# A change to a kernel

A Trainium2 kernel in Tile for eight cores. Each change is traced through the code before it is run; then its result is given, and at the end why.

## The inputs

From the reference program:

~~~python
D_MODEL = 2048
BATCH = 1
SEQ = 256
DEPTH = 2
N_A = DEPTH // 2
N_B = DEPTH - N_A
A_HEADS = 16
Q_LORA = 512
KV_LORA = 512
NOPE_DIM = 128
ROPE_DIM = 64
V_DIM = 128
ROPE_THETA = 10000.0
B_HEADS = 16
B_HEAD_DIM = 128
D_FF = 4 * D_MODEL
Q_BLOCK = 128
NORM_EPS = 1e-6
kernel_name = "yoco_mla_stickbreaking_trunk"
_drawn_inputs = setup_float32
def setup_float32(seed: int = 0) -> dict:
    key = jax.random.key(0)
    ks = jax.random.split(key, 24)
    f32 = jnp.float32
    def w(k, shape, fan_in):
        return jax.random.normal(k, shape, f32) * (fan_in ** -0.5)
    def gain(k, shape):
        return 1.0 + 0.05 * jax.random.normal(k, shape, f32)
    return {
        "x": jax.random.normal(ks[0], (BATCH, SEQ, D_MODEL), f32),
        "a_pre_g": gain(ks[1], (N_A, D_MODEL)),
        "a_post_g": gain(ks[2], (N_A, D_MODEL)),
        "a_w_dq_dkv": w(ks[3], (N_A, D_MODEL, Q_LORA + KV_LORA + ROPE_DIM), D_MODEL),
        "a_q_norm_g": gain(ks[4], (N_A, Q_LORA)),
        "a_kv_norm_g": gain(ks[5], (N_A, KV_LORA)),
        "a_w_uq": w(ks[6], (N_A, Q_LORA, A_HEADS * (NOPE_DIM + ROPE_DIM)), Q_LORA),
        "a_w_ukv": w(ks[7], (N_A, KV_LORA, A_HEADS * (NOPE_DIM + V_DIM)), KV_LORA),
        "a_w_o": w(ks[8], (N_A, A_HEADS * V_DIM, D_MODEL), A_HEADS * V_DIM),
        "kv_norm_g": gain(ks[9], (D_MODEL,)),
        "w_kv_shared": w(ks[10], (D_MODEL, 2 * B_HEADS * B_HEAD_DIM), D_MODEL),
        "b_pre_g": gain(ks[11], (N_B, D_MODEL)),
        "b_post_g": gain(ks[12], (N_B, D_MODEL)),
        "b_w_q": w(ks[13], (N_B, D_MODEL, B_HEADS * B_HEAD_DIM), D_MODEL),
        "b_w_o": w(ks[14], (N_B, B_HEADS * B_HEAD_DIM, D_MODEL), B_HEADS * B_HEAD_DIM),
        "mlp_pre_g": gain(ks[15], (DEPTH, D_MODEL)),
        "mlp_post_g": gain(ks[16], (DEPTH, D_MODEL)),
        "mlp_w_up": w(ks[17], (DEPTH, D_MODEL, D_FF), D_MODEL),
        "mlp_w_down": w(ks[18], (DEPTH, D_FF, D_MODEL), D_FF),
    }
def setup_float32(seed=0):
    import zlib
    import numpy as np
    out = dict(_drawn_inputs(seed))
    spreads = {}
    factors = {'b_pre_g': 6.251}
    for name, (base, spread) in spreads.items():
        noise = np.random.default_rng([zlib.crc32(name.encode()), seed]).standard_normal(out[name].shape)
        drawn = base * np.exp(spread * noise) if base else spread * noise
        out[name] = __import__('jax').numpy.asarray(drawn.astype(out[name].dtype))
    for name, factor in factors.items():
        out[name] = (out[name] * factor).astype(out[name].dtype)
    return out
def setup_inputs():
    return {k: jnp.asarray(v).astype(jnp.bfloat16) for k, v in setup_float32(0).items()}
~~~

## The kernel

This version passes the check below.

~~~python
import numpy as np
import ml_dtypes
import concourse.bass as bass
import concourse.tile as tile
from concourse import mybir
BF = mybir.dt.bfloat16
F32 = mybir.dt.float32
ACT = mybir.ActivationFunctionType
ALU = mybir.AluOpType
AX = mybir.AxisListType
ALL8 = ("core_a", "core_b", "hbm")
EPS = 1e-6
D = 2048
NC_ = 16
NEG = -1.0e30
def input_shard_spec():
    return {
        "a_pre_g": (None, ALL8),
        "a_w_dq_dkv": (None, ALL8, None),
        "a_w_uq": (None, None, ALL8),
        "a_w_ukv": (None, None, ALL8),
        "a_w_o": (None, ALL8, None),
        "b_w_q": (None, None, ALL8),
        "b_w_o": (None, ALL8, None),
        "mlp_w_up": (None, None, ALL8),
        "mlp_w_down": (None, ALL8, None),
    }
def _tables():
    p = np.arange(128)
    ident = np.eye(128, dtype=np.float32)
    ones = np.ones((128, 128), np.float32)
    causal_kq = np.where(p[:, None] > p[None, :], NEG, 0.0)
    causal_qk = np.where(p[None, :] > p[:, None], NEG, 0.0)
    strict_kq = np.where(p[:, None] >= p[None, :], NEG, 0.0)
    sel = (p[:, None] % 16 == np.arange(16)[None, :]).astype(np.float32)
    own = (p[:, None] // 8 == np.arange(16)[None, :]).astype(np.float32)
    tb = np.concatenate([ident, ones, causal_kq, causal_qk, strict_kq, sel, own], axis=1).astype(ml_dtypes.bfloat16)
    pos = np.arange(256, dtype=np.float32)
    inv = (10000.0 ** (-np.arange(0, 64, 2, dtype=np.float32) / 64)).astype(np.float32)
    ang = (pos[:, None] * inv[None, :]).astype(np.float32)
    c, s = np.cos(ang).T, np.sin(ang).T
    cos = np.concatenate([c, c, c, c], axis=0)
    sin = np.concatenate([-s, s, -s, s], axis=0)
    suffix = np.where(p[:, None] > p[None, :], -1.0, 0.0)
    tf = np.concatenate([cos, sin, suffix], axis=1).astype(np.float32)
    rope = np.stack([cos[0:64], sin[0:64]], axis=0).reshape(2, 64, 2, 8, 16)
    rope = rope.transpose(3, 1, 2, 0, 4).reshape(512, 64).astype(np.float32)
    return tb, tf, rope
class _Pinned:
    def __init__(self, tc, eng):
        self.tc, self.eng, self.last, self.on = tc, eng, None, False
    def __getattr__(self, name):
        f = getattr(self.eng, name)
        def call(*a, **k):
            i = f(*a, **k)
            if self.on and self.last is not None:
                self.tc.add_manual_dep(i.ins, self.last.ins.name,
                                       mybir.DependencyInfo(mybir.DependencyClass.NoSync, mybir.DependencyReason.DATA),
                                       reason="issue order")
            if hasattr(i, "ins"):
                self.last = i
            return i
        return call
def kernel(tc, ins, outs):
    nc = tc.nc
    ins = {k: v[:] for k, v in ins.items()}
    out = outs[0][0]
    V, A, T, P, SY = _Pinned(tc, nc.vector), _Pinned(tc, nc.scalar), nc.tensor, nc.gpsimd, nc.sync
    def pinned(fn, *a):
        V.on = A.on = True
        r = fn(*a)
        V.on = A.on = False
        return r
    tb_np, tf_np, to_np = _tables()
    to_d = nc.inline_tensor(to_np, name="tbl_o")
    tb_d = nc.inline_tensor(tb_np, name="tbl_b")
    tf_d = nc.inline_tensor(tf_np, name="tbl_f")
    pid = SY.partition_id()
    import contextlib
    es = contextlib.ExitStack()
    with es:
        cst = es.enter_context(tc.sbuf_pool(name="cst", bufs=1))
        wk = es.enter_context(tc.sbuf_pool(name="wk", bufs=2))
        wp = es.enter_context(tc.sbuf_pool(name="wp", bufs=8))
        ea_es = contextlib.ExitStack()
        ea = ea_es.enter_context(tc.sbuf_pool(name="ea", bufs=1))
        pb = es.enter_context(tc.psum_pool(name="pb", bufs=6))
        py = es.enter_context(tc.psum_pool(name="py", bufs=1))
        def ps(dt=F32, cols=512):
            return pb.tile([128, cols], dt, tag="big", name="psb")
        def w_(shape, dt, tag, bufs=None):
            return wk.tile(shape, dt, tag=tag, name=tag, **({"bufs": bufs} if bufs else {}))
        A.preload_act_table_set("natural_log_exp_and_others")
        recent = []
        win = [3]
        def ld(dst, src):
            i = SY.dma_start(out=dst, in_=src)
            window = win[0]
            if len(recent) >= window:
                tc.add_manual_dep(i.ins, recent[-window].ins.name,
                                  mybir.DependencyInfo(mybir.DependencyClass.Sync, mybir.DependencyReason.DATA),
                                  reason="load window")
            recent.append(i)
        def ldw(dst, src, n):
            m = dst.shape[1] // n
            for i in range(n):
                ld(dst[:, m * i:m * i + m], src[:, m * i:m * i + m])
        rows = lambda ap: ap.rearrange("(c p) -> c p", p=128)
        kpf = lambda ap: ap.rearrange("(c p) f -> p c f", p=128)
        x2 = ins["x"][0]
        dq = ins["a_w_dq_dkv"][0]
        tb = cst.tile([128, tb_np.shape[1]], BF, name="tb")
        ident, ones, m_kq, m_qk, m_st, sel, own = (
            tb[:, 0:128], tb[:, 128:256], tb[:, 256:384], tb[:, 384:512], tb[:, 512:640], tb[:, 640:656], tb[:, 656:672])
        g0r = ea.tile([10, 128], BF, name="g0r")
        g1r = ea.tile([128, 128], BF, name="g1r")
        A.dma_start(out=tb[:], in_=tb_d[:, :])
        A.dma_start(out=g0r[0:2, :], in_=rows(ins["a_pre_g"].flatten()))
        tf = cst.tile([128, 640], F32, name="tf")
        cosT, sinT, sufF = tf[:, 0:256], tf[:, 256:512], tf[:, 512:640]
        cf = cst.tile([128, 3, 128], F32, name="cf")
        nonesF, onesF, identF = cf[:, 0, :], cf[:, 1, :], cf[:, 2, :]
        jk = ea.tile([128, 128], BF, name="jk")
        P.memset(jk[:], 0.25)
        P.memset(nonesF, -1.0)
        P.memset(onesF, 1.0)
        xs = [ea.tile([128, 256], BF, name=f"x{h}") for h in range(2)]
        wd = ea.tile([128, 2, 1088], BF, name="wd")
        xo = ea.tile([32, D], BF, name="xo")
        for h in range(2):
            ld(xs[h][:], x2[128 * h:128 * h + 128, bass.ds(pid * 256, 256)])
        for j in range(2):
            ld(wd[:, j, :], dq[128 * j:128 * j + 128, :])
        for h in range(2):
            ld(xo[16 * h:16 * h + 16, :], x2[bass.ds(pid * 16 + 128 * h, 16), :])
        ropeO = ea.tile([64, 2, 2, 16], F32, name="ropeO")
        ld(ropeO[:].rearrange("p h e t -> p (h e t)"), to_d[bass.ds(pid * 64, 64), :])
        wuq = ea.tile([128, 4, 384], BF, name="wuq")
        ld(wuq[:], kpf(ins["a_w_uq"][0]))
        wukv = ea.tile([128, 4, 2, 256], BF, name="wukv")
        ldw(wukv[:].rearrange("p c h f -> p c (h f)"), kpf(ins["a_w_ukv"][0]), 2)
        ld(tf[:, 0:512], tf_d[:, 0:512])
        A.dma_start(out=g0r[2:6, :], in_=rows(ins["a_q_norm_g"].flatten()))
        A.dma_start(out=g0r[6:10, :], in_=rows(ins["a_kv_norm_g"].flatten()))
        P.dma_start(out=g1r[0:16, :], in_=rows(ins["a_post_g"].flatten()))
        P.dma_start(out=g1r[16:48, :], in_=rows(ins["mlp_pre_g"].flatten()))
        P.dma_start(out=g1r[48:80, :], in_=rows(ins["mlp_post_g"].flatten()))
        P.dma_start(out=g1r[80:96, :], in_=rows(ins["kv_norm_g"].flatten()))
        P.dma_start(out=g1r[96:112, :], in_=rows(ins["b_pre_g"].flatten()))
        P.dma_start(out=g1r[112:128, :], in_=rows(ins["b_post_g"].flatten()))
        wo = [None, None]
        def load_wo(i, pool):
            wo[i] = pool.tile([128, 2, D], BF, name=f"wo{i}")
            src = (ins["a_w_o"] if i == 0 else ins["b_w_o"])[0]
            for j in range(2):
                for k in range(2):
                    ld(wo[i][:, k, 1024 * j:1024 * j + 1024], src[128 * k:128 * k + 128, 1024 * j:1024 * j + 1024])
        load_wo(0, ea)
        ld(sufF, tf_d[:, 512:640])
        up, dn = [[], []], [[], []]
        def load_mlp(l, extra=(), mid=None):
            extra = list(extra)
            for i in range(4):
                t = extra.pop(0) if extra else wp.tile([128, 4096], BF, tag="mw", name=f"up{l}{i}")
                tv = t[:].rearrange("p (c f) -> p c f", c=16)
                ldw(tv, kpf(ins["mlp_w_up"][l][:, 256 * i:256 * i + 256]), 4)
                up[l].append(tv)
            if mid:
                mid()
            for i in range(4):
                t = extra.pop(0) if extra else wp.tile([128, 4096], BF, tag="mw", name=f"dn{l}{i}")
                dn[l].append(t[:].rearrange("p (k f) -> p k f", k=2))
            for j in range(2):
                for i in range(4):
                    src = ins["mlp_w_down"][l][256 * i:256 * i + 256, :].rearrange("(k p) f -> p k f", p=128)
                    for k in range(2):
                        ld(dn[l][i][:, k, 1024 * j:1024 * j + 1024], src[:, k, 1024 * j:1024 * j + 1024])
        load_mlp(0, mid=lambda: win.__setitem__(0, 4))
        lat = [cst.tile([128, 8, 144], BF, name=f"lat{h}") for h in range(2)]
        rsb = [[cst.tile([128, 1024], BF, name=f"rs{h}{j}") for j in range(2)] for h in range(2)]
        agb = [cst.tile([128, 8, 256], BF, name=f"ag{h}") for h in range(2)]
        sgb = [cst.tile([128, 8, 16], F32, name=f"sg{h}") for h in range(2)]
        fin = agb
        hres = [cst.tile([128, 16, 16], F32, name=f"h{h}") for h in range(2)]
        hgn = [cst.tile([128, 16, 16], F32, name=f"hg{h}") for h in range(2)]
        epsc = cst.tile([128, 1], F32, name="epsc")
        V.memset(epsc[:], EPS)
        kr = cst.tile([128, 2, 256], BF, name="kr")
        V.memset(kr[:], 0.0)
        g = cst.tile([128, 152], F32, name="g")
        gg = cst.tile([128, 4, 16], F32, name="gg")
        xT = [ea.tile([128, 2, 128], BF, name=f"xT{h}") for h in range(2)]
        evx = ea.tile([128, 2, 16], F32, name="evx")
        rx = ea.tile([128, 2, 16], F32, name="rx")
        wqr = ea.tile([128, 4, 2, 64], BF, name="wqr")
        wqx = ea.tile([128, 4, 2, 64], BF, name="wqx")
        qT = cst.tile([128, 2, 256], BF, name="qT")
        qr = cst.tile([128, 256], BF, name="qr")
        kT = cst.tile([128, 2, 256], BF, name="kT")
        vt = [cst.tile([128, 2, 128], BF, name=f"v{h}") for h in range(2)]
        oT = [cst.tile([128, 2, 128], BF, name=f"oT{h}") for h in range(2)]
        ev2 = [cst.tile([128, 16], F32, name=f"ev2{h}") for h in range(2)]
        hid = [cst.tile([128, 8, 128], BF, name=f"hid{h}") for h in range(2)]
        shared = [t[:] for t in lat + rsb[0] + rsb[1] + agb + sgb]
        cc = es.enter_context(tc.collective(replica_groups=[list(range(8))], shared_outs=shared, sems=38))
        slot = iter(cc.sems)
        def send(dst, src, **pat):
            s = next(slot)
            inc = cc.remote_dma_broadcast_einops(dst, src, remote_sem=s, **pat)
            cc.wait_inc(s, inc, acquire=[dst])
        es.enter_context(tc.manual_schedule(engines={mybir.EngineType.PE, mybir.EngineType.SP}))
        gv = lambda i: g[:, 16 * i:16 * i + 16]
        g_apost, g_mpre, g_mpost, g_kvn, g_bpre, g_bpost = (
            gv(0), [gv(1), gv(2)], [gv(3), gv(4)], gv(5), gv(6), gv(7))
        g_apre, g_lat = g[:, 128:130], g[:, 130:138]
        def bct(ap, n=16):
            return ap.unsqueeze(2).to_broadcast([128, ap.shape[1], n])
        def b1(ap, n=2):
            return ap.unsqueeze(1).to_broadcast([128, n, ap.shape[1]])
        def rstd(dst, src, scale, shape, bias=None):
            ln = w_(shape, F32, "ln")
            A.activation(ln[:], src, ACT.Ln, scale=scale, bias=bias[:] if bias is not None else 0.0)
            A.activation(dst, ln[:], ACT.Exp, scale=-0.5)
        ab = lambda ap, a=2: ap.rearrange("p (a b) -> p a b", a=a)
        fl = lambda ap: ap.rearrange("p a b -> p (a b)")
        def e_(shape, dt, tag):
            return ea.tile(shape, dt, tag=tag, name=tag)
        def spin(n):
            pj = ps()
            for _ in range(n):
                T.matmul(pj[:, 0:128], lhsT=jk[:], rhs=jk[:], start=True, stop=True)
        def gains0():
            pg = ps(BF, 32)
            T.transpose(pg[:, 0:10], g0r[:], ident[0:10, 0:10])
            V.tensor_copy(g[:, 128:138], pg[:, 0:10])
        def gains1():
            pg = ps(BF, 128)
            T.transpose(pg[:], g1r[:], ident)
            V.tensor_copy(g[:, 0:128], pg[:])
            V.tensor_tensor(gg[:, 0, :], g_apost, g_mpre[0], ALU.mult)
            V.tensor_tensor(gg[:, 1, :], g_bpost, g_mpre[1], ALU.mult)
        def x_tr(h):
            p_ = ps(BF, 256)
            for j in range(2):
                T.transpose(p_[:, 128 * j:128 * j + 128], xs[h][:, 128 * j:128 * j + 128], ident)
            V.tensor_tensor(xT[h][:], ab(p_[:]), bct(g_apre, 128), ALU.mult)
        def latent(h):
            ls = e_([128, 1088], BF, f"ls{h}")
            pp = [ps() for _ in range(3)]
            for i, (c0, c1) in enumerate(((0, 512), (512, 1024), (1024, 1088))):
                for j in range(2):
                    T.matmul(pp[i][:, 0:c1 - c0], lhsT=xT[h][:, j, :], rhs=wd[:, j, c0:c1], start=j == 0, stop=j == 1)
                if i == 1:
                    V.tensor_copy(ls[:, c0:c1], pp[i][:, 0:c1 - c0])
                else:
                    A.activation(ls[:, c0:c1], pp[i][:, 0:c1 - c0], ACT.Copy)
            a2a = dict(rearrange="R (S t) f -> S (R t) f", sizes={"t": 16})
            send(rsb[h][0][:], ls[:, 0:1024], **a2a)
            send(rsb[h][1][:, 0:64], ls[:, 1024:1088], **a2a)
        def x_stat():
            pst = py.tile([128, 32], F32, tag="st", name="pst")
            for h in range(2):
                sq = w_([128, 16, 16], BF, "sq")
                A.activation(sq[:], hres[h][:], ACT.Square)
                for c in range(16):
                    T.matmul(pst[:, 16 * h:16 * h + 16], lhsT=ones, rhs=sq[:, c, :], start=c == 0, stop=c == 15)
            vx = e_([128, 2, 16], F32, "vx")
            V.tensor_scalar(fl(vx[:]), pst[:], 1.0 / D, EPS, ALU.mult, ALU.add)
            V.tensor_scalar(fl(evx[:]), fl(vx[:]), EPS, None, ALU.mult)
            rstd(fl(rx[:]), fl(vx[:]), 1.0, [128, 32])
        def lat_post(h):
            pyl = py.tile([128, 16, 16], F32, tag="y", name="pyt")
            for c in range(8):
                T.matmul(pyl[:, c, :], lhsT=rsb[h][0][:, 128 * c:128 * c + 128], rhs=sel, start=True, stop=True)
            sq = e_([128, 8, 16], BF, f"sql{h}")
            A.activation(sq[:], pyl[:, 0:8, :], ACT.Square)
            t1 = e_([128, 8, 16], F32, f"t1l{h}")
            V.tensor_tensor(t1[:], pyl[:, 0:8, :], bct(g_lat), ALU.mult)
            T.matmul(pyl[0:64, 8, :], lhsT=rsb[h][1][:, 0:64], rhs=sel, start=True, stop=True)
            lb = e_([128, 9, 16], BF, f"lb{h}")
            kw = e_([64, 2, 16], F32, f"kw{h}")
            V.tensor_tensor(kw[:, 0, :], pyl[0:64, 8, :], rx[0:64, h, :], ALU.mult)
            V.tensor_copy(kw[0:32, 1, :], kw[32:64, 0, :])
            V.tensor_copy(kw[32:64, 1, :], kw[0:32, 0, :])
            V.tensor_tensor(kw[:], kw[:], ropeO[:, h], ALU.mult)
            V.tensor_tensor(lb[0:64, 8, :], kw[:, 0, :], kw[:, 1, :], ALU.add)
            V.tensor_copy(lb[64:128, 8, :], lb[0:64, 8, :])
            yield
            pst = py.tile([128, 32], F32, tag="st", name="pst")
            for j in range(2):
                for c in range(4):
                    T.matmul(pst[:, 16 * j:16 * j + 16], lhsT=ones, rhs=sq[:, 4 * j + c, :], start=c == 0, stop=c == 3)
            ms = e_([128, 2, 16], F32, f"msl{h}")
            V.scalar_tensor_tensor(ms[:], ab(pst[:]), 1.0 / 512, b1(evx[:, h, :]), ALU.mult, ALU.add)
            sc = e_([128, 2, 16], F32, f"scl{h}")
            rstd(fl(sc[:]), fl(ms[:]), 1.0, [128, 32])
            V.tensor_tensor(lb[:, 0:8, :].rearrange("p (j c) t -> p j c t", j=2), t1[:].rearrange("p (j c) t -> p j c t", j=2),
                            sc[:].unsqueeze(2).to_broadcast([128, 2, 4, 16]), ALU.mult)
            send(lat[h][:], fl(lb[:]), repeat="R p f -> S p R f")
        def prep_uq():
            w4 = wuq[:].rearrange("p c (h f) -> p c h f", h=2)
            V.tensor_copy(wqr[:], w4[:, :, :, 128:192])
            V.tensor_copy(wqx[:, :, :, 0:32], w4[:, :, :, 160:192])
            V.tensor_copy(wqx[:, :, :, 32:64], w4[:, :, :, 128:160])
        def prep_xo():
            po = ps(BF, 512)
            for c in range(16):
                T.transpose(po[:, 32 * c:32 * c + 32], xo[:, 128 * c:128 * c + 128], ident[0:32, 0:32])
            pv = po[:].rearrange("p (c h t) -> p c h t", c=16, h=2)
            for h in range(2):
                V.tensor_copy(hres[h][:], pv[:, :, h, :])
        def prep_hg():
            for h in range(2):
                P.tensor_tensor(hgn[h][:], hres[h][:], bct(g_mpre[0]), ALU.mult)
        def qkv_a(h):
            tk = slice(128 * h, 128 * h + 128)
            lv4 = lat[h][:].rearrange("p r (c t) -> p r c t", c=9)
            lr = lambda c: lv4[:, :, c, :]
            pq = ps()
            for j in range(2):
                for c in range(4):
                    T.matmul(r8(pq[:, 128 * j:128 * j + 128]), lhsT=wuq[:, c, 192 * j:192 * j + 128], rhs=lr(c), start=c == 0, stop=c == 3)
            A.activation(qT[:, :, tk], ab(pq[:, 0:256]), ACT.Copy)
            pr = ps()
            for j, w in enumerate((wqr, wqx)):
                for c in range(4):
                    T.matmul(r8(pr[:, 128 * j:128 * j + 128]), lhsT=fl(w[:, c, :, :]), rhs=lr(c), start=c == 0, stop=c == 3)
            for j in range(2):
                q = slice(64 * j, 64 * j + 64)
                P.tensor_copy(r8(kr[q, j, tk]), lv4[q, :, 8, :])
            cs = e_([128, 2, 128], F32, f"csq{h}")
            V.tensor_tensor(cs[:, 0, :], cosT[:, tk], pr[:, 0:128], ALU.mult)
            V.tensor_tensor(cs[:, 1, :], sinT[:, tk], pr[:, 128:256], ALU.mult)
            V.tensor_tensor(qr[:, tk], cs[:, 0, :], cs[:, 1, :], ALU.add)
            yield
            pk = ps()
            for j in range(2):
                for c in range(4):
                    T.matmul(r8(pk[:, 128 * j:128 * j + 128]), lhsT=wukv[:, c, j, 0:128], rhs=lr(4 + c), start=c == 0, stop=c == 3)
            lv = e_([128, 4, 128], BF, f"lv{h}")
            P.tensor_copy(lv[:].rearrange("p c (r t) -> p r c t", r=8), lv4[:, :, 4:8, :])
            V.tensor_copy(kT[:, :, tk], ab(pk[:, 0:256]))
            yield
            pv = ps()
            for c in range(4):
                T.matmul(pv[:, 0:256], lhsT=lv[:, c, :], rhs=wukv[:, c, :, 128:256], start=c == 0, stop=c == 3)
            A.activation(fl(vt[h][:]), pv[:, 0:256], ACT.Copy)
        def attn_a(h):
            tk = slice(128 * h, 128 * h + 128)
            nk = h + 1
            pS, pT = ps(), ps()
            for j in range(2):
                o = pS[:, 256 * j:256 * j + 128 * nk]
                T.matmul(o, lhsT=qT[:, j, tk], rhs=kT[:, j, 0:128 * nk], start=True, stop=False)
                T.matmul(o, lhsT=qr[:, tk], rhs=kr[:, j, 0:128 * nk], start=False, stop=False)
                T.matmul(pS[:, 256 * j + 128 * h:256 * j + 128 * h + 128], lhsT=ident, rhs=m_qk, start=False, stop=True)
            nm = w_([128, 2], F32, "nm")
            V.tensor_reduce(nm[:], ab(pS[:])[:, :, 0:128 * nk], AX.X, ALU.max, negate=True)
            dm = w_([128, 2, 128], BF, "dm")
            for j in range(2):
                V.tensor_scalar(dm[:, j, :], ident, nm[:, j:j + 1], None, ALU.mult)
            yield
            for kb in range(nk):
                ks = slice(128 * kb, 128 * kb + 128)
                for j in range(2):
                    o = pT[:, 256 * kb + 128 * j:256 * kb + 128 * j + 128]
                    T.matmul(o, lhsT=kT[:, j, ks], rhs=qT[:, j, tk], start=True, stop=False)
                    T.matmul(o, lhsT=kr[:, j, ks], rhs=qr[:, tk], start=False, stop=False)
                    if kb == h:
                        T.matmul(o, lhsT=ident, rhs=m_kq, start=False, stop=False)
                    T.matmul(o, lhsT=ones, rhs=dm[:, j, :], start=False, stop=True)
            pt = w_([128, 512], BF, "pt")
            A.activation(pt[:, 0:256 * nk], pT[:, 0:256 * nk], ACT.Exp, scale=192.0 ** -0.5)
            yield
            po = ps()
            for kb in range(nk):
                T.matmul(po[:, 256:512], lhsT=ones, rhs=pt[:, 256 * kb:256 * kb + 256], start=kb == 0, stop=kb == nk - 1)
            for j in range(2):
                for kb in range(nk):
                    T.matmul(po[:, 128 * j:128 * j + 128], lhsT=vt[kb][:, j, :],
                             rhs=pt[:, 256 * kb + 128 * j:256 * kb + 128 * j + 128], start=kb == 0, stop=kb == nk - 1)
            rs = w_([128, 256], F32, "rsum", 1)
            ln = w_([128, 256], F32, "lsum", 1)
            A.activation(ln[:], po[:, 256:512], ACT.Ln)
            A.activation(rs[:], ln[:], ACT.Exp, scale=-1.0)
            V.tensor_tensor(fl(oT[h][:]), po[:, 0:256], rs[:], ALU.mult)
        def evac_send(h, prods):
            for j in range(2):
                sb = w_([128, 1024], BF, "send", 4)
                pp = [ps(), ps()]
                yield from prods[j](pp)
                A.activation(sb[:, 0:512], pp[0][:], ACT.Copy)
                V.tensor_copy(sb[:, 512:1024], pp[1][:])
                send(rsb[h][j][:], sb[:], rearrange="R (S t) f -> S (R t) f", sizes={"t": 16})
                yield
        def evac_send4(h, prods):
            for j in range(2):
                sb = w_([128, 1024], BF, "send", 4)
                pp = [ps(), ps()]
                gen = prods[j](pp, True)
                for gi in range(2):
                    o = 512 * gi
                    for _ in range(2):
                        next(gen, None)
                    A.activation(sb[:, o:o + 512], pp[gi][:], ACT.Copy)
                    send(rsb[h][j][:, o:o + 512], sb[:, o:o + 512], rearrange="R (S t) f -> S (R t) f", sizes={"t": 16})
                    yield
        def wo_(i, h):
            def mk(pi):
                def mm(pp):
                    for gi in range(2):
                        c0 = 1024 * pi + 512 * gi
                        for j in range(2):
                            T.matmul(pp[gi][:], lhsT=oT[h][:, j, :], rhs=wo[i][:, j, c0:c0 + 512], start=j == 0, stop=j == 1)
                    return iter(())
                return mm
            return evac_send(h, [mk(pi) for pi in range(2)])
        def stat_mm(sq):
            pst = py.tile([128, 32], F32, tag="st", name="pst")[:, 0:16]
            for c in range(16):
                T.matmul(pst, lhsT=ones, rhs=sq[:, c, :], start=c == 0, stop=c == 15)
            return pst
        def post(h, gcrit, gpost, gnext2, mlp, mode):
            pyt = py.tile([128, 16, 16], F32, tag="y", name="pyt")
            sq = w_([128, 16, 16], BF, "sq")
            t1 = w_([128, 16, 16], F32, "t1")
            pst = py.tile([128, 32], F32, tag="st", name="pst")[:, 0:16]
            def part_sum(j):
                for c in range(8 * j, 8 * j + 8):
                    T.matmul(pst, lhsT=ones, rhs=sq[:, c, :], start=c == 0, stop=c == 15)
            for j in range(2):
                cs = slice(8 * j, 8 * j + 8)
                for c in range(8 * j, 8 * j + 8):
                    T.matmul(pyt[:, c, :], lhsT=rsb[h][j][:, 128 * (c % 8):128 * (c % 8) + 128], rhs=sel, start=True, stop=True)
                if j == 1:
                    part_sum(0)
                A.activation(sq[:, cs, :], pyt[:, cs, :], ACT.Square)
                V.tensor_tensor(t1[:, cs, :], pyt[:, cs, :], bct(gcrit[:, cs]), ALU.mult)
                yield
            part_sum(1)
            r = w_([128, 16], F32, "r")
            if mlp:
                ms = w_([128, 16], F32, "msp")
                V.scalar_tensor_tensor(ms[:], pst, 1.0 / D, ev2[h][:], ALU.mult, ALU.add)
                rstd(r[:], ms[:], 1.0, [128, 16])
            else:
                rstd(r[:], pst, 1.0 / D, [128, 16], epsc)
            rb = b1(r[:], 16)
            V.tensor_tensor(t1[:], t1[:], rb, ALU.mult)
            hb = w_([128, 256], BF, "hb")
            hb3 = hb[:].rearrange("p (c t) -> p c t", c=16)
            V.tensor_tensor(hb3, t1[:], hgn[h][:] if mode == "mlp" else hres[h][:], ALU.add)
            send(agb[h][:], hb[:], repeat="R p f -> S p R f")
            if mode == "mlp":
                t2 = w_([128, 16, 16], F32, "t2")
                V.on = True
                V.tensor_tensor(t2[:], pyt[:], bct(gpost), ALU.mult)
                V.tensor_tensor(t2[:], t2[:], rb, ALU.mult)
                V.tensor_tensor(hres[h][:], t2[:], hres[h][:], ALU.add)
                V.on = False
            else:
                V.tensor_tensor(hres[h][:], t1[:], hres[h][:], ALU.add)
            sq2 = w_([128, 16, 16], BF, "sq")
            A.activation(sq2[:], hres[h][:], ACT.Square)
            yield
            pst2 = stat_mm(sq2)
            if mode == "mlp":
                v = w_([128, 16], F32, "v")
                V.tensor_scalar(v[:], pst2, 1.0 / D, EPS, ALU.mult, ALU.add)
                V.scalar_tensor_tensor(ev2[h][:], v[:], EPS, v[:], ALU.mult, ALU.mult)
            else:
                sr = w_([128, 16], F32, "sr")
                rstd(sr[:], pst2, 1.0 / D, [128, 16], epsc)
                send(sgb[h][:], sr[:], repeat="R p f -> S p R f")
                V.tensor_tensor(hgn[h][:], hres[h][:], bct(gnext2), ALU.mult)
        hTs, evc = [None, None], [None, None]
        def fin_prep(h):
            hp = hgn[h][:].rearrange("p a b -> p (a b)")
            V.tensor_copy(hp.rearrange("p (e t c) -> p c e t", e=2, c=8), hres[h][:].rearrange("p (c e) t -> p c e t", e=2))
            yield
            pf = ps(F32, 256)
            for e in range(2):
                T.matmul(pf[:, 128 * e:128 * e + 128], lhsT=hp[:, 128 * e:128 * e + 128], rhs=identF, start=True, stop=True)
            hTs[h] = w_([128, 256], F32, "hT")
            V.tensor_copy(hTs[h][:], pf[:])
            evc[h] = w_([128, 1], F32, "evc")
            tmp = w_([128, 16], F32, "v")
            V.scalar_tensor_tensor(tmp[:], ev2[h][:], 1.0, own, ALU.mult, ALU.mult, accum_out=evc[h][:])
        def fin_(h, g_, splits):
            pyt = py.tile([128, 16, 16], F32, tag="y", name="pyt")
            pst = py.tile([128, 32], F32, tag="st", name="pst")[:, 0:16]
            sq = w_([128, 16, 16], BF, "sq")
            t1 = w_([128, 256], F32, "t1")
            t1v = t1[:].rearrange("p (e t c) -> p c e t", e=2, c=8)
            c0 = 0
            for c1 in splits:
                for c in range(c0, c1):
                    T.matmul(pyt[:, c, :], lhsT=rsb[h][c // 8][:, 128 * (c % 8):128 * (c % 8) + 128], rhs=sel, start=True, stop=True)
                A.activation(sq[:, c0:c1, :], pyt[:, c0:c1, :], ACT.Square)
                V.tensor_tensor(t1v[:, c0 // 2:c1 // 2], pyt[:, c0:c1, :].rearrange("p (c e) t -> p c e t", e=2),
                                bct(g_[:, c0:c1]).rearrange("p (c e) t -> p c e t", e=2), ALU.mult)
                yield
                for c in range(c0, c1):
                    T.matmul(pst, lhsT=ones, rhs=sq[:, c, :], start=c == 0, stop=c == 15)
                c0 = c1
            pf = ps(F32, 256)
            for e in range(2):
                T.matmul(pf[:, 128 * e:128 * e + 128], lhsT=t1[:, 128 * e:128 * e + 128], rhs=identF, start=True, stop=True)
            tmp = w_([128, 16], F32, "v")
            vc = w_([128, 1], F32, "vc")
            V.scalar_tensor_tensor(tmp[:], pst, 1.0 / D, own, ALU.mult, ALU.mult, accum_out=vc[:])
            lc, rc = w_([128, 1], F32, "lc"), w_([128, 1], F32, "rc")
            A.activation(lc[:], vc[:], ACT.Ln, bias=evc[h][:])
            A.activation(rc[:], lc[:], ACT.Exp, scale=-0.5)
            fs = w_([128, 256], BF, "fs")
            V.scalar_tensor_tensor(fs[:], pf[:], rc[:], hTs[h][:], ALU.mult, ALU.add)
            dst = out[128 * h:128 * h + 128, :].rearrange("(r t) (c f) -> (t c) r f", t=16, f=256)
            n = 64 if h == 0 else 32
            for k in range(128 // n):
                q = slice(n * k, n * k + n)
                send(fin[h][q], fs[q, :], repeat="R p f -> S p R f")
                (SY if k % 2 == 0 else A).dma_start(out=dst[q], in_=fin[h][q])
        def hsrc(h, c):
            return agb[h][:].rearrange("p r (c t) -> p r c t", c=16)[:, :, c, :]
        def r8(ap):
            return ap.rearrange("p (r t) -> p r t", r=8)
        def up_(l, h):
            for q in range(2):
                p_ = ps()
                for j in range(4):
                    n = 4 * q + j
                    for c in range(16):
                        T.matmul(r8(p_[:, 128 * j:128 * j + 128]),
                                 lhsT=up[l][n // 2][:, c, 128 * (n % 2):128 * (n % 2) + 128], rhs=hsrc(h, c),
                                 start=c == 0, stop=c == 15)
                        if c == 7:
                            yield
                    if j == 3:
                        rl = w_([128, 512], F32, "rl")
                        A.activation(rl[:], p_[:], ACT.Relu)
                        V.tensor_tensor(fl(hid[h][:, 4 * q:4 * q + 4, :]), rl[:], p_[:], ALU.mult)
                    yield
        def down_(l, h, last=False):
            def mk(pi):
                def mm(pp, by_group=False):
                    order = [(0, 0), (1, 0), (0, 1), (1, 1)] if pi == 0 and not by_group else [(0, 0), (0, 1), (1, 0), (1, 1)]
                    for n, (gi, kh) in enumerate(order):
                        c0 = 1024 * pi + 512 * gi
                        for k in range(4 * kh, 4 * kh + 4):
                            T.matmul(pp[gi][:], lhsT=hid[h][:, k, :], rhs=dn[l][k // 2][:, k % 2, c0:c0 + 512],
                                     start=k == 0, stop=k == 7)
                        if n < 3 or by_group:
                            yield
                return mm
            return (evac_send4 if last else evac_send)(h, [mk(pi) for pi in range(2)])
        def prep_b():
            for c in range(16):
                V.on = A.on = True
                V.tensor_scalar(wq[:, c, :], wq[:, c, :], g_bpre[:, c:c + 1], 128.0 ** -0.5, ALU.mult, ALU.mult)
                V.tensor_scalar(wkv[:, c, :, :], wkv[:, c, :, :], g_kvn[:, c:c + 1], None, ALU.mult)
                V.on = A.on = False
                yield
        def qkv_b(h):
            tk = slice(128 * h, 128 * h + 128)
            sb = b1(sgb[h][:].rearrange("p r t -> p (r t)"))
            p1 = ps()
            specs = [(0, wq, None, 0), (1, wq, None, 1), (2, wkv, 0, 0), (3, wkv, 0, 1), (0, wkv, 1, 0), (1, wkv, 1, 1)]
            for n, (i, w, sec, hd) in enumerate(specs):
                if n == 4:
                    p2 = ps()
                p_ = p1 if n < 4 else p2
                for c in range(16):
                    l = w[:, c, 128 * hd:128 * hd + 128] if sec is None else w[:, c, sec, 128 * hd:128 * hd + 128]
                    T.matmul(r8(p_[:, 128 * i:128 * i + 128]), lhsT=l, rhs=hsrc(h, c), start=c == 0, stop=c == 15)
                    if c == 7:
                        yield
                if n == 3:
                    V.tensor_tensor(qT[:, :, tk], ab(p1[:, 0:256]), sb, ALU.mult)
                    V.tensor_tensor(kT[:, :, tk], ab(p1[:, 256:512]), sb, ALU.mult)
                yield
            vT = w_([128, 2, 128], BF, "vT")
            V.tensor_tensor(vT[:], ab(p2[:, 0:256]), sb, ALU.mult)
            yield
            p3 = ps(BF, 256)
            for j in range(2):
                T.transpose(p3[:, 128 * j:128 * j + 128], vT[:, j, :], ident)
            A.activation(fl(vt[h][:]), p3[:], ACT.Copy)
        def attn_b(h):
            tk = slice(128 * h, 128 * h + 128)
            nk = h + 1
            W = 256 * nk
            pz = ps()
            for kb in range(nk):
                for j in range(2):
                    o = pz[:, 256 * kb + 128 * j:256 * kb + 128 * j + 128]
                    T.matmul(o, lhsT=kT[:, j, 128 * kb:128 * kb + 128], rhs=qT[:, j, tk], start=True, stop=kb != h)
                    if kb == h:
                        T.matmul(o, lhsT=ident, rhs=m_st, start=False, stop=True)
            z = pz[:, 0:W]
            az = w_([128, 512], F32, "az", 1)
            A.activation(az[:, 0:W], z, ACT.Abs)
            A.activation(az[:, 0:W], az[:, 0:W], ACT.Exp, scale=-1.0)
            A.activation(az[:, 0:W], az[:, 0:W], ACT.Ln, bias=1.0)
            sp = w_([128, 512], F32, "sp", 1)
            V.scalar_tensor_tensor(sp[:, 0:W], z, 0.0, az[:, 0:W], ALU.max, ALU.add)
            zl = w_([128, 512], F32, "zl", 1)
            V.scalar_tensor_tensor(zl[:, 0:W], z, 0.0, az[:, 0:W], ALU.min, ALU.subtract)
            yield
            pu = ps()
            for kb in range(nk):
                o = pu[:, 256 * kb:256 * kb + 256]
                T.matmul(o, lhsT=sufF, rhs=sp[:, 256 * kb:256 * kb + 256], start=True, stop=kb == nk - 1)
                if kb < nk - 1:
                    T.matmul(o, lhsT=nonesF, rhs=sp[:, 256:512], start=False, stop=True)
            V.tensor_tensor(zl[:, 0:W], zl[:, 0:W], pu[:, 0:W], ALU.add)
            pt = w_([128, 512], BF, "pt")
            A.activation(pt[:, 0:W], zl[:, 0:W], ACT.Exp)
            yield
            po = ps()
            for j in range(2):
                for kb in range(nk):
                    T.matmul(po[:, 128 * j:128 * j + 128], lhsT=vt[kb][:, j, :],
                             rhs=pt[:, 256 * kb + 128 * j:256 * kb + 128 * j + 128], start=kb == 0, stop=kb == nk - 1)
            V.tensor_copy(fl(oT[h][:]), po[:, 0:256])
        def run(*gs):
            for q in gs:
                for _ in q:
                    pass
        def step(q, n=1):
            for _ in range(n):
                next(q, None)
        def weave(main, at):
            k = 0
            for _ in main:
                for q in at.get(k, ()):
                    next(q, None)
                k += 1
        def every(bg, n, m, at=None):
            t = {k: list(v) for k, v in (at or {}).items()}
            for k in range(0, m, n):
                t.setdefault(k, []).append(bg)
            return t
        V.tensor_copy(identF, ident)
        spin(28)
        gains0()
        x_tr(0)
        x_tr(1)
        latent(0)
        latent(1)
        prep_xo()
        x_stat()
        prep_uq()
        gains1()
        prep_hg()
        spin(16)
        lp = [lat_post(h) for h in range(2)]
        step(lp[0])
        run(lp[0])
        step(lp[1])
        run(lp[1])
        spin(24)
        qa = [qkv_a(h) for h in range(2)]
        aa = [attn_a(h) for h in range(2)]
        step(qa[0], 2)
        step(aa[0])
        run(qa[0])
        step(qa[1])
        step(aa[0])
        step(qa[1])
        run(aa[0])
        run(qa[1])
        run(wo_(0, 0))
        mkpost = lambda l, h: post(h, gg[:, l, :], g_apost if l == 0 else g_bpost, None, False, "mlp")
        p0, p1 = mkpost(0, 0), mkpost(0, 1)
        step(aa[1])
        step(aa[1])
        step(p0)
        run(aa[1])
        step(p0)
        step(p0)
        run(wo_(0, 1))
        run(p0)
        step(p1)
        spin(20)
        step(p1)
        u = up_(0, 0)
        step(u, 2)
        step(p1)
        ea_es.close()
        la = es.enter_context(tc.sbuf_pool(name="la", bufs=1, reuse_waits="tile"))
        wq = la.tile([128, 16, 256], BF, name="wq")
        wkv = la.tile([128, 16, 2, 256], BF, name="wkv")
        bq = kpf(ins["b_w_q"][0])
        bkv = [kpf(ins["w_kv_shared"][:, bass.ds(pid * 256 + 2048 * j, 256)]) for j in range(2)]
        for m in range(4):
            cs = slice(4 * m, 4 * m + 4)
            ld(wq[:, cs], bq[:, cs])
            for j in range(2):
                ld(wkv[:, cs, j, :], bkv[j][:, cs])
        load_wo(1, la)
        weave(u, {8: [p1]})
        load_mlp(1, [la.tile([128, 4096], BF, name=f"mwx{i}") for i in range(3)])
        pbg = prep_b()
        run(up_(0, 1), p1)
        weave(down_(0, 0), {k: [pbg] for k in range(8)})
        q0 = post(0, g_mpost[0], g_mpost[0], g_mpre[1], True, "b")
        weave(down_(0, 1), {0: [pbg], 1: [pbg, pbg], 2: [q0], 3: [q0, pbg], 4: [q0, pbg], 5: [pbg], 6: [q0, pbg], 7: [pbg]})
        run(pbg)
        q1 = post(1, g_mpost[0], g_mpost[0], g_mpre[1], True, "b")
        k0, k1 = qkv_b(0), qkv_b(1)
        ab0, ab1 = attn_b(0), attn_b(1)
        step(k0, 3)
        step(q1)
        step(k0, 2)
        step(q1)
        step(k0, 1)
        step(q1)
        step(k0, 4)
        step(ab0)
        step(k0, 2)
        step(ab0)
        run(k0)
        step(q1)
        step(k1, 2)
        run(ab0, q1)
        run(wo_(1, 0))
        p0 = mkpost(1, 0)
        step(k1, 5)
        step(p0)
        step(k1, 1)
        step(p0)
        step(k1, 1)
        step(p0)
        step(ab1)
        run(k1)
        u = up_(1, 0)
        step(u, 2)
        step(ab1)
        step(u, 2)
        step(p0)
        run(ab1)
        step(u, 2)
        run(wo_(1, 1))
        p1 = mkpost(1, 1)
        weave(u, {4: [p1], 5: [p1], 7: [p1]})
        weave(down_(1, 0), {3: [p1], 4: [p1]})
        f0 = fin_(0, g_mpost[1], (8, 16))
        fp = [fin_prep(h) for h in range(2)]
        weave(up_(1, 1), {0: [fp[0]], 1: [fp[0]], 3: [f0], 5: [f0], 7: [f0], 9: [fp[1]], 11: [fp[1]]})
        run(*fp, f0)
        run(down_(1, 1, True))
        run(fin_(1, g_mpost[1], (8, 12, 16)))
~~~

## The check

Each version is built for the chip and then run in the instruction-level simulator with its race detector on. The run must end, and the outputs must be finite and agree with the reference within bounds. A version can fail by a data race, a semaphore race, a deadlock, NaN or inf, wrong values, a read of memory that it has not written, or a refusal by the build. The simulator fills memory that was never written with NaN and refuses most reads of bytes that still belong to an earlier tile. Tile gives a tile its slot at its first write; tiles of one tag take their slots in the order in which the code first writes them, while other ready work may be reordered; a deadlock over slots is found when the kernel is built. The race detector takes semaphore waits and drains, with what follows from them, as order. Queue order serves between TensorE's matmuls and transposes, except in the row-tile case below; on another engine it does not order a compute instruction's write after an earlier compute instruction's read, whatever the distance. It also counts as data races, when nothing orders them, two engines on one PSUM bank and 32-partition quadrant, reads included; two matmuls from different row tiles of one tiling mode into one bank and quadrant; and two Pool instructions in which different Q7 cores both read or both write the same 16 partitions, the cores being counted from each operand's start partition. A wait on an engine's compute instruction covers its earlier compute instructions. Most reads of SBUF or PSUM bytes last written under another tensor's name are refused, padding included.

## Change 1, to the kernel above

~~~diff
--- before.py
+++ after.py
@@ -93,13 +93,16 @@
         A.preload_act_table_set("natural_log_exp_and_others")
         recent = []
         win = [3]
+        sync = mybir.DependencyInfo(mybir.DependencyClass.Sync, mybir.DependencyReason.DATA)
+        gate = [None]
         def ld(dst, src):
             i = SY.dma_start(out=dst, in_=src)
+            if gate[0] is not None:
+                tc.add_manual_dep(i.ins, gate[0].ins.name, sync, reason="load gate")
+                gate[0] = None
             window = win[0]
             if len(recent) >= window:
-                tc.add_manual_dep(i.ins, recent[-window].ins.name,
-                                  mybir.DependencyInfo(mybir.DependencyClass.Sync, mybir.DependencyReason.DATA),
-                                  reason="load window")
+                tc.add_manual_dep(i.ins, recent[-window].ins.name, sync, reason="load window")
             recent.append(i)
         def ldw(dst, src, n):
             m = dst.shape[1] // n
@@ -129,17 +132,20 @@
         xo = ea.tile([32, D], BF, name="xo")
         for h in range(2):
             ld(xs[h][:], x2[128 * h:128 * h + 128, bass.ds(pid * 256, 256)])
+        for h in range(2):
+            ld(xo[16 * h:16 * h + 16, :], x2[bass.ds(pid * 16 + 128 * h, 16), :])
         for j in range(2):
             ld(wd[:, j, :], dq[128 * j:128 * j + 128, :])
-        for h in range(2):
-            ld(xo[16 * h:16 * h + 16, :], x2[bass.ds(pid * 16 + 128 * h, 16), :])
         ropeO = ea.tile([64, 2, 2, 16], F32, name="ropeO")
+        wuq = ea.tile([128, 4, 384], BF, name="wuq")
+        wukv = ea.tile([128, 4, 2, 256], BF, name="wukv")
+        ldw(wuq[:], kpf(ins["a_w_uq"][0]), 2)
         ld(ropeO[:].rearrange("p h e t -> p (h e t)"), to_d[bass.ds(pid * 64, 64), :])
-        wuq = ea.tile([128, 4, 384], BF, name="wuq")
-        ld(wuq[:], kpf(ins["a_w_uq"][0]))
-        wukv = ea.tile([128, 4, 2, 256], BF, name="wukv")
-        ldw(wukv[:].rearrange("p c h f -> p c (h f)"), kpf(ins["a_w_ukv"][0]), 2)
-        ld(tf[:, 0:512], tf_d[:, 0:512])
+        def load_att():
+            ldw(wukv[:].rearrange("p c h f -> p c (h f)"), kpf(ins["a_w_ukv"][0]), 2)
+            ld(tf[:, 0:512], tf_d[:, 0:512])
+            load_wo(0, ea)
+            load_up(0, (0, 1))
         A.dma_start(out=g0r[2:6, :], in_=rows(ins["a_q_norm_g"].flatten()))
         A.dma_start(out=g0r[6:10, :], in_=rows(ins["a_kv_norm_g"].flatten()))
         P.dma_start(out=g1r[0:16, :], in_=rows(ins["a_post_g"].flatten()))
@@ -155,27 +161,23 @@
             for j in range(2):
                 for k in range(2):
                     ld(wo[i][:, k, 1024 * j:1024 * j + 1024], src[128 * k:128 * k + 128, 1024 * j:1024 * j + 1024])
-        load_wo(0, ea)
-        ld(sufF, tf_d[:, 512:640])
         up, dn = [[], []], [[], []]
-        def load_mlp(l, extra=(), mid=None):
+        def load_up(l, which, extra=()):
             extra = list(extra)
-            for i in range(4):
+            for i in which:
                 t = extra.pop(0) if extra else wp.tile([128, 4096], BF, tag="mw", name=f"up{l}{i}")
                 tv = t[:].rearrange("p (c f) -> p c f", c=16)
                 ldw(tv, kpf(ins["mlp_w_up"][l][:, 256 * i:256 * i + 256]), 4)
                 up[l].append(tv)
-            if mid:
-                mid()
+        def load_dn(l):
             for i in range(4):
-                t = extra.pop(0) if extra else wp.tile([128, 4096], BF, tag="mw", name=f"dn{l}{i}")
+                t = wp.tile([128, 4096], BF, tag="mw", name=f"dn{l}{i}")
                 dn[l].append(t[:].rearrange("p (k f) -> p k f", k=2))
             for j in range(2):
                 for i in range(4):
                     src = ins["mlp_w_down"][l][256 * i:256 * i + 256, :].rearrange("(k p) f -> p k f", p=128)
                     for k in range(2):
                         ld(dn[l][i][:, k, 1024 * j:1024 * j + 1024], src[:, k, 1024 * j:1024 * j + 1024])
-        load_mlp(0, mid=lambda: win.__setitem__(0, 4))
         lat = [cst.tile([128, 8, 144], BF, name=f"lat{h}") for h in range(2)]
         rsb = [[cst.tile([128, 1024], BF, name=f"rs{h}{j}") for j in range(2)] for h in range(2)]
         agb = [cst.tile([128, 8, 256], BF, name=f"ag{h}") for h in range(2)]
@@ -294,7 +296,7 @@
             V.scalar_tensor_tensor(ms[:], ab(pst[:]), 1.0 / 512, b1(evx[:, h, :]), ALU.mult, ALU.add)
             sc = e_([128, 2, 16], F32, f"scl{h}")
             rstd(fl(sc[:]), fl(ms[:]), 1.0, [128, 32])
-            V.tensor_tensor(lb[:, 0:8, :].rearrange("p (j c) t -> p j c t", j=2), t1[:].rearrange("p (j c) t -> p j c t", j=2),
+            hbi[h] = V.tensor_tensor(lb[:, 0:8, :].rearrange("p (j c) t -> p j c t", j=2), t1[:].rearrange("p (j c) t -> p j c t", j=2),
                             sc[:].unsqueeze(2).to_broadcast([128, 2, 4, 16]), ALU.mult)
             send(lat[h][:], fl(lb[:]), repeat="R p f -> S p R f")
         def prep_uq():
@@ -420,6 +422,7 @@
             for c in range(16):
                 T.matmul(pst, lhsT=ones, rhs=sq[:, c, :], start=c == 0, stop=c == 15)
             return pst
+        hbi = [None, None]
         def post(h, gcrit, gpost, gnext2, mlp, mode):
             pyt = py.tile([128, 16, 16], F32, tag="y", name="pyt")
             sq = w_([128, 16, 16], BF, "sq")
@@ -450,6 +453,7 @@
             hb = w_([128, 256], BF, "hb")
             hb3 = hb[:].rearrange("p (c t) -> p c t", c=16)
             V.tensor_tensor(hb3, t1[:], hgn[h][:] if mode == "mlp" else hres[h][:], ALU.add)
+            hbi[h] = V.last
             send(agb[h][:], hb[:], repeat="R p f -> S p R f")
             if mode == "mlp":
                 t2 = w_([128, 16, 16], F32, "t2")
@@ -645,18 +649,22 @@
         gains0()
         x_tr(0)
         x_tr(1)
+        prep_xo()
         latent(0)
         latent(1)
-        prep_xo()
+        gate[0] = V.last
+        load_att()
         x_stat()
         prep_uq()
         gains1()
         prep_hg()
-        spin(16)
+        spin(6)
         lp = [lat_post(h) for h in range(2)]
         step(lp[0])
+        spin(4)
         run(lp[0])
         step(lp[1])
+        spin(4)
         run(lp[1])
         spin(24)
         qa = [qkv_a(h) for h in range(2)]
@@ -669,21 +677,31 @@
         step(qa[1])
         run(aa[0])
         run(qa[1])
+        spin(6)
         run(wo_(0, 0))
+        gate[0] = V.last
+        ld(sufF, tf_d[:, 512:640])
+        load_up(0, (2, 3))
         mkpost = lambda l, h: post(h, gg[:, l, :], g_apost if l == 0 else g_bpost, None, False, "mlp")
         p0, p1 = mkpost(0, 0), mkpost(0, 1)
         step(aa[1])
+        spin(14)
         step(aa[1])
         step(p0)
+        spin(6)
         run(aa[1])
         step(p0)
         step(p0)
+        gate[0] = hbi[0]
+        win[0] = 4
+        load_dn(0)
         run(wo_(0, 1))
-        run(p0)
-        step(p1)
-        spin(20)
+        spin(12)
         step(p1)
         u = up_(0, 0)
+        step(u, 2)
+        step(p1)
+        step(p0)
         step(u, 2)
         step(p1)
         ea_es.close()
@@ -699,7 +717,8 @@
                 ld(wkv[:, cs, j, :], bkv[j][:, cs])
         load_wo(1, la)
         weave(u, {8: [p1]})
-        load_mlp(1, [la.tile([128, 4096], BF, name=f"mwx{i}") for i in range(3)])
+        load_up(1, range(4), [la.tile([128, 4096], BF, name=f"mwx{i}") for i in range(3)])
+        load_dn(1)
         pbg = prep_b()
         run(up_(0, 1), p1)
         weave(down_(0, 0), {k: [pbg] for k in range(8)})
~~~

### Trace

1. Hunks in order.
- `ld`: a one-shot `gate`, adding one Sync dependency to the next load. The window code is unchanged apart from the shared `sync` object.
- Loads: `xo` moves before `wd`. `wuq` goes in two pieces. `wukv`, `tf[:, 0:512]`, `wo0`, `up00` and `up01` move into `load_att()`.
- `load_mlp` is split into `load_up` and `load_dn` (tag "mw", 8 slots).
- `hbi[h]` records a V instruction in `lat_post` and `post`.
- Driver start: `prep_xo` moves up, `load_att` is gated after `latent(1)`, and the spins change.
- Driver middle: gated loads of `sufF`, `up02`, `up03` and `dn0`. The last part of `p0` moves behind two parts of `p1`. This touches PSUM tags "st" and "y" in `py` (bufs=1).
- Layer 1: `load_up(1, range(4), ...)`, then `load_dn(1)`.

2. New names: does any closure run before its names exist? `load_att` refers to `load_wo` and `load_up`, defined further down, but it is called in the driver after `latent(1)`. `hbi = [None, None]` is assigned before `post` is defined, and `lat_post` uses it only when stepped. `gate[0] = V.last` takes the object the `_Pinned` wrapper stored, which has `.ins`. `hbi[0]` is read after the third `step(p0)`, whose body runs `hbi[h] = V.last`. All are bound.

3. Gates: can a gate close a cycle on SP, whose order is fixed by `manual_schedule`?
- First gate: V's copy in `latent(1)`. It needs `xT[1]`, `wd` and PE work, all fed by `xs`, `wd`, `g0r` and `tb`, which are issued before the gate. `xo` and `ropeO` also precede it.
- Second gate: the last V copy of `wo_(0, 0)`. It needs `wukv`, `tf` and `wo0`, all loaded by `load_att`, earlier on SP.
- Third gate: the hb add of `post(0)`. It needs `hgn`, `gg` and the arrival of `rsb[0]`, none behind the gated `dn0` loads.
- `up0` consumers come later still. No cycle arises from the gates themselves.

4. Moved loads: is anything read before it is written? `cosT`/`sinT` are read in `qkv_a`, after `load_att` in code order. `wuq` is read by `prep_uq`, also after its load. `sufF` is first read in `attn_b`, far after its `ld`. `wo[0]` becomes a tile in `load_att`, before `wo_(0, 0)` runs; the closure reads `wo[i]` only then. `prep_xo` reads `xo` and `ident`, both loaded. `up[0]` receives indices 0, 1 and then 2, 3, in list order, all before `up_(0, 0)` is stepped. Every reader follows its writer in the trace.

5. Tag "mw": first writes are up00, up01, up02, up03, dn00 to dn03, filling the 8 slots. In layer 1 the three `mwx` tiles serve up10 to up12; up13 and dn10 to dn13 take the slots of up00 to up03 and dn00. `load_dn` has no `extra`, but the old code had used up all three in the up loop too, so the sequence is the same. The last of these waits for `down_(0, 1)`, whose work does not depend on layer 1 weights. No cycle.

6. The "st" slot around `post`. `py = es.enter_context(tc.psum_pool(name="py", bufs=1))`, so tag "st" has one slot, shared by every `post` statistic. The body of `post` in parts:
- Part 1 (j=0): `pyt` columns 0..7, `sq`, `t1`; `pst` is named but not written.
- Part 2 (j=1): `pyt` columns 8..15, then `part_sum(0)`, eight matmuls c=0..7 with `start=c == 0`. This is the first write of `pst`, which takes the slot.
- Part 3: `part_sum(1)`, c=8..15, `stop=c == 15`, then `rstd(r[:], pst, ...)` reads it. Only after that read can the slot be released.
- Part 4: `pst2 = stat_mm(sq2)`, a new tile of tag "st", 16 matmuls.

7. Run the middle driver by hand. `p0` is stepped three times (once after the second `step(aa[1])`, twice after `run(aa[1])`), so it stands before part 4. Its own `pst` has been read by `rstd`. The old driver then did `run(p0)`, finishing part 4, before any `p1` step. The new driver runs:
- `step(p1)`: part 1 of p1, writing "y".
- `step(u, 2)`: two yields of `up_`, on tag "big" only.
- `step(p1)`: part 2 of p1. `part_sum(0)` makes p1's `pst` the holder of "st".
- `step(p0)`: part 4 of p0. `stat_mm` wants "st" for `pst2`.
- `step(u, 2)`.
- `step(p1)`: part 3 of p1: `part_sum(1)` and the `rstd` read.

8. Is p1's `pst` free when `pst2` is first written? Its accessors include the eight matmuls of `part_sum(1)` and the `rstd` read, all of which belong to the later `step(p1)`. The slot is therefore not free, and the release depends on those later instructions.

9. Could PE reach `part_sum(1)` of p1 first? `tc.manual_schedule(engines={mybir.EngineType.PE, mybir.EngineType.SP})` fixes PE to the order of the code, and PE is the engine of `T.matmul`. In that order all 16 matmuls of `pst2` stand ahead of `part_sum(1)`. The first `pst2` matmul waits for the release; the release waits for matmuls behind it on the same queue. That is a cycle.

10. Could a second slot exist? "big" takes 6 banks, "y" and "st" one each. The Trainium skill's PSUM page gives 8 banks of 2 KiB per partition, and Tile pads a PSUM tile to one bank; all 8 are taken and bufs=1 is explicit. `[:, 0:16]` on the tile does not alter its slot. Could p0's `pst2` take the slot before p1's `pst`? First writes of one tag follow the code, which puts p1's first. Nothing opens the cycle.

11. Remaining places. "y": p0's `pyt` was last read in its part 3, before p1's part 1, so no cycle there. wk tag "sq" has 2 slots: p0's `sq` and `sq2`, then p1's `sq`, which takes the slot of p0's `sq`, already read. p1's `sq2` comes after part 4 has read p0's. Later `post` pairs finish one before the next one's part 2, for instance `step(p0)` before `p1 = mkpost(1, 1)`, so the overlap is unique to the new order. The added spins take "big" tiles that nothing reads, released after their own matmuls.

12. Weighing: the gates, moved loads and weight slots close. The single "st" slot is requested by p0's `pst2` while p1's half-summed `pst` still holds it, with PE order fixed. This is certain on every schedule and is met while slots are allocated, before any simulation. The forecast is a deadlock found by the build.

Verdict before the run: it deadlocks (chance of passing: 3 in 100).

### Result

The version deadlocked.

~~~text
concourse.bass_interp.DeadlockException: Deadlock detected!
Tile pst_859 (needed by I-860, InstMatmult from kernel.py::423) is waiting for a slot of tag 'st' of pool 'py' (bufs=1); all of that tag's slots are held by pst_813.
Tile up13_1079 (needed by I-1080, InstDMACopy from kernel.py::99) is waiting for a slot of tag 'mw' of pool 'wp' (bufs=8); all of that tag's slots are held by dn00_755, dn01_756, dn02_757, dn03_758, up00_294, up01_299, up02_627, up03_632.
If the tiles on a line above must be live at the same time, raise bufs= for their tag or give some of them another tag.
Core 0, ins I-861, InstMatmult from kernel.py::423 deadlocked waiting for instruction I-860, InstMatmult from kernel.py::423 to start in instruction I-861
Core 0, ins I-862, InstMatmult from kernel.py::423 deadlocked waiting for instruction I-861, InstMatmult from kernel.py::423 to start in instruction I-862
Core 0, ins I-870, InstMatmult from kernel.py::423 deadlocked waiting for instruction I-869, InstMatmult from kernels/tile_own_0
~~~

## Trying a fix

Step 9 found this fault: `pst_859` is p0's `pst2`, and the holder `pst_813` is p1's half-summed `pst`. The `up13` line likely only follows the stalled PE queue. The repair must finish p0's statistic before p1's `part_sum(0)`; `py` has no spare bank.

~~~diff
--- before.py
+++ after.py
@@ -701,6 +701,6 @@
         u = up_(0, 0)
         step(u, 2)
+        step(p0)
         step(p1)
-        step(p0)
         step(u, 2)
         step(p1)
~~~

Now `pst2` of p0 takes "st" after `rstd` read its `pst`, and its own V read precedes p1's `part_sum(0)`, so every release stands ahead of the next write. The "y" and "sq" orders hold, and `u` still has 12 yields for index 8 of the weave. The remaining risk is a fault in the gated loads that the deadlock hid; their producers and readers appear ordered, so a pass is likely. Chance of passing: 88 in 100.

The patched version passed the check.

The pass confirms that placing `pst2` of p0 ahead of p1's `part_sum(0)` removes the cycle with every load gate kept; the patched version was not run on a chip. The patch cures the fault and gives up only the place of p0's last part behind p1's second. "must finish p0's statistic before p1's `part_sum(0)`" is too strict: after the third `step(p1)`, with its `rstd` read, "st" would be free too; no run tested that.

## Why change 1 failed

The rule comes from the code and the check's text: tag "st" of pool `py` has `bufs=1`, tiles of one tag are first written in code order, and `manual_schedule` keeps PE in code order. Every PE instruction on which the release of the slot depends has to stand before the next tile's first matmul. The starting kernel's `run(p0)` ahead of every `step(p1)` protected these lines.

On a chip. The build stops while the instructions are being ordered, so no program exists and nothing reaches a chip.

The trace in hindsight. Steps 6 to 9 decided it, and they hold: the part-by-part list of `post`, the hand run of the driver, the release that depends on `part_sum(1)`, and the fixed PE order. The pass of the patched version, which leaves the load gates, the moved loads and the "mw" sequence as they were, bears out steps 3 to 5. The up13 line does not contradict step 5: those slots likely stay held only because PE has stopped. Step 12 names no second fault, and the run shows none.

To carry over. When a change interleaves two generators that share a tag on an engine with fixed order, list each part's first write and last use of that tag's tiles. Where the live tiles already fill the tag's `bufs` slots, here one, check that no part makes that engine wait for a slot whose release needs work placed later on the same engine.
